# A change to a kernel

A Trainium2 kernel in raw Bass. Each change is traced through the code before it is run; then its result is given, and at the end why.

## The inputs

From the reference program:

~~~python
D_MODEL = 1024
BATCH = 1
SEQ = 512
DEPTH = 2
GRID_W = 64
CTX_LEN = 256
EPS = 1e-6
ROPE_BASE = 10000.0
CHUNK = 64
GLA_HEADS = 4
GLA_DK = D_MODEL // 16
GLA_DV = D_MODEL // 8
GLA_RANK = 16
GLA_TAU = 16.0
MLSTM_HEADS = 4
MLSTM_DH = D_MODEL // 8
MIX_WIDTH = GLA_HEADS * GLA_DV + MLSTM_HEADS * MLSTM_DH
EVEN_SIZES = (GLA_HEADS * GLA_DK, GLA_HEADS * GLA_DK, GLA_HEADS * GLA_DV, GLA_HEADS * GLA_DV, 2 * GLA_RANK,
              MLSTM_HEADS * MLSTM_DH, MLSTM_HEADS * MLSTM_DH, MLSTM_HEADS * MLSTM_DH, MLSTM_HEADS * MLSTM_DH,
              4 * MLSTM_HEADS)
EVEN_IN = sum(EVEN_SIZES)
NA_HEADS = 16
NA_DH = D_MODEL // NA_HEADS
NA_WIN_H = 8
NA_WIN_W = 16
D_FF = ((8 * D_MODEL // 3 + 255) // 256) * 256
FFN_CONV = 3
kernel_name = 'hybrid_gla_mlstm_natten_convffn_dit'
_drawn_inputs = setup_inputs
def setup_inputs(seed: int = 0) -> dict:
    key = jax.random.key(seed)
    ks = jax.random.split(key, 24)
    n_even = (DEPTH + 1) // 2
    n_odd = DEPTH // 2
    D = D_MODEL
    nrm = lambda k, shape, s: jax.random.normal(k, shape, jnp.float32) * s
    in_gate_b = nrm(ks[12], (n_even, 2, 1, MLSTM_HEADS), 0.1)
    fg_gate_b = jnp.linspace(3.0, 6.0, MLSTM_HEADS, dtype=jnp.float32)[None, None, None, :] + nrm(ks[13], (n_even, 2, 1, MLSTM_HEADS), 0.1)
    return {
        'x': nrm(ks[0], (BATCH, SEQ, D), 1.0),
        'c': nrm(ks[1], (BATCH, D), 1.0),
        'ctx': nrm(ks[2], (BATCH, CTX_LEN, D), 1.0),
        'c_ctx': nrm(ks[3], (D,), 1.0),
        'mod_w': nrm(ks[4], (DEPTH, D, 6 * D), 0.5 * D ** -0.5),
        'mod_b': nrm(ks[5], (DEPTH, 6 * D), 0.02),
        'norm_mix_w': 1.0 + nrm(ks[6], (DEPTH, D), 0.02),
        'norm_ffn_w': 1.0 + nrm(ks[7], (DEPTH, D), 0.02),
        'ev_w_in': nrm(ks[8], (n_even, D, EVEN_IN), D ** -0.5),
        'ev_w_out': nrm(ks[9], (n_even, MIX_WIDTH, D), MIX_WIDTH ** -0.5),
        'gla_a_up': nrm(ks[10], (n_even, 2, GLA_RANK, GLA_HEADS * GLA_DK), GLA_RANK ** -0.5),
        'gla_a_bias': nrm(ks[11], (n_even, 2, GLA_HEADS * GLA_DK), 0.1),
        'gla_norm_w': 1.0 + nrm(ks[14], (n_even, GLA_DV), 0.02),
        'ml_gate_bias': jnp.concatenate([in_gate_b, fg_gate_b], axis=2),
        'ml_norm_w': 1.0 + nrm(ks[15], (n_even, MLSTM_DH), 0.02),
        'na_w_qkv': nrm(ks[16], (n_odd, D, 3 * D), D ** -0.5),
        'na_w_out': nrm(ks[17], (n_odd, D, D), D ** -0.5),
        'na_rpb': nrm(ks[18], (n_odd, NA_HEADS, 2 * NA_WIN_H - 1, 2 * NA_WIN_W - 1), 0.05),
        'ffn_w_up': nrm(ks[19], (DEPTH, D, 2 * D_FF), D ** -0.5),
        'ffn_conv_w': nrm(ks[20], (DEPTH, FFN_CONV, D_FF), FFN_CONV ** -0.5),
        'ffn_conv_b': nrm(ks[21], (DEPTH, D_FF), 0.02),
        'ffn_w_down': nrm(ks[22], (DEPTH, D_FF, D), D_FF ** -0.5),
        'final_norm_w': 1.0 + nrm(ks[23], (D,), 0.02),
    }
def setup_inputs(seed=0):
    import zlib
    import numpy as np
    out = dict(_drawn_inputs(seed))
    spreads = {}
    factors = {'norm_mix_w': 6.264,
     'norm_ffn_w': 6.066,
     'gla_a_bias': 8.0,
     'gla_norm_w': 8.0,
     'ml_norm_w': 63.519,
     'na_rpb': 64.0,
     'ffn_conv_b': 8.0,
     'final_norm_w': 8.293}
    for name, (base, spread) in spreads.items():
        noise = np.random.default_rng([zlib.crc32(name.encode()), seed]).standard_normal(out[name].shape)
        drawn = base * np.exp(spread * noise) if base else spread * noise
        out[name] = __import__('jax').numpy.asarray(drawn.astype(out[name].dtype))
    for name, factor in factors.items():
        out[name] = (out[name] * factor).astype(out[name].dtype)
    return out
~~~

## The kernel

This version passes the check below. Parts that the changes do not touch are left out, as marked.

~~~python
from contextlib import ExitStack, contextmanager
import numpy as np
import concourse.bass as bass
from concourse import mybir
ALU = mybir.AluOpType
ACT = mybir.ActivationFunctionType
AX_X = mybir.AxisListType.X
F32 = mybir.dt.float32
F32R = mybir.dt.float32r
P = 128
D = 1024
KT = D // P
N_CTX, N_LAT = 256, 512
N_TOK = N_CTX + N_LAT
CTX, LAT = slice(0, N_CTX), slice(N_CTX, N_TOK)
TILES = N_TOK // P
# ... lines 17 to 22 left out
GLA_PAIRS = HEADS // 2
GLA_TAU = 16.0
NA_HEADS, NA_DH = 16, 64
NA_WIN_W = 16
NA_TILES = N_LAT // P
NA_SLOTS = 6
N_NA = NA_HEADS // 2 * NA_TILES
D_FF = ((8 * D // 3 + 255) // 256) * 256
# ... lines 31 to 36 stand in the diff
S_V = N_FIRST
S_OUT0 = N_IN + N_V
STEPS = TILES
P1_SLOTS = 2 * STEPS
P1_FIRST, P1_STEPS = N_FIRST, 8 * KT
P2_SLOTS = 2 * TILES
CX_BEHIND = 3
P2_FIRST, P2_STEPS = N_FIRST + 8, 8 * KT
# ... lines 45 to 63 left out
NEG = -1e30
V_NMIX, V_NFFN, V_NFIN = 0, 16, 32
# ... lines 66 to 71 left out
V_N = V_CCOL + 2 * KT
# ... lines 73 to 92 left out
def mod_of(s):
    if s < S_UP0:
        return MOD_FIRST + s
    turn, place = (s - S_UP0) // 4, (s - S_UP0) % 4
    first = MOD_FIRST + S_UP0
    return 8 * KT + 3 * turn + place - 1 if place else first + turn
# ... lines 99 to 104 left out
        self.sem, self.base, self.k, self.per, self.i = sem, 0, 0, 0, 0
    def count(self):
        return self.base + self.k + self.per * self.i if self.per else self.base + self.k
class Part:
    def __init__(self, whole, base):
        self.whole, self.base = whole, base
    def at(self, n):
        return self.whole.sem, self.base + n
# ... lines 113 to 115 left out
    def one(self, signal):
        signal.k += 1
        self.newest = signal
        return signal.sem, 1
    def last(self):
        return self.newest.sem, self.newest.count()
# ... lines 122 to 132 left out
def build(nc, xT, start_d, vecs, consts_d, rope_d, reset_d, a_up_d, na_bias_d, c_rows, weights, rows_d, outT):
    ctx = ExitStack()
    with ctx:
        SB0 = 16512
        T = N_TOK * 4
        place = [SB0]
        def at(name, shape, off, dt=F32):
            assert off % 32 == 0
            return nc.alloc_sbuf_tensor_at(name, shape, dt, offset=off)
# ... lines 142 to 157 left out
        vec = take("vec", [P, V_N])
# ... lines 159 to 185 left out
        fout = at("fout", [P, KT, N_LAT], ar + 5 * T)
# ... lines 187 to 262 left out
        ps = ctx.enter_context(nc.psum_tensor("ps", [P, 8, 512], F32))
# ... lines 264 to 276 left out
        hi_ready, lo_ready, block_used = map(sem, ("hi_ready", "lo_ready", "block_used"))
# ... lines 278 to 282 left out
        act_own, dve_own, pool_own = map(sem, ("act_own", "dve_own", "pool_own"))
        ones_ready, c_ready, pre_ready = map(sem, ("ones_ready", "c_ready", "pre_ready"))
        norm_root, norm_rt, norm_spread = map(sem, ("norm_root", "norm_rt", "norm_spread"))
# ... lines 286 to 291 left out
        acc_added, sq_ready_n, sq_summed, t_ready, u_hi, u_lo = map(sem, (
# ... lines 293 to 306 left out
        norm = [Norm(n, direct) for n, direct in enumerate(DIRECT)]
# ... lines 308 to 357 left out
        ORDER = [list(range(TILES)), [1, 0, 5, 4, 3, 2]]
        UNITS = [(n, z, ORDER[z][n]) for n in range(TILES) for z in range(2)]
# ... lines 360 to 452 left out
        def _(sp):
            sp.dma_start(vec[:, :], vecs).then_inc(vec_loaded.sem, 16)
            sp.dma_start(ident[:, :], consts_d[:, 0:P]).then_inc(ident_loaded.sem, 16)
            sp.dma_start(c_both[:, :, :], c_rows).then_inc(c_loaded.sem, 16)
            def load(r, i, used, least, turn=4):
                if used is not None:
                    sp.wait_ge(used.sem, least + 4 * i)
                src = weights[r] if isinstance(i, int) else \
                    weights[bass.ds(i * turn + r, 1), :, :].rearrange("a p n -> (a p) n")
                sp.dma_start(raw[:, r % 4, :], src).then_inc(raw_loaded[r % 4].sem, 16)
            def run(a, b, used, least):
                turns = (b - a) // 4
                if turns > 1:
                    with sp.Fori(0, turns) as i:
# ... lines 467 to 471 left out
            def load_scale(k):
                sp.dma_start(start_w[:, 0, k, :], start_d[:, 0, k, :]).then_inc(sc_loaded[k].sem, 16)
            def load_x(j):
                sp.dma_start(h[:, 2 * j:2 * j + 2, :], xT[:, 2 * j:2 * j + 2, :]).then_inc(x_loaded[j].sem, 16)
            def load_shift(j):
                sp.dma_start(start_w[:, 1, 2 * j:2 * j + 2, :], start_d[:, 1, 2 * j:2 * j + 2, :])\
                  .then_inc(sh_loaded[j].sem, 16)
            def load_scales(j):
                sp.dma_start(start_w[:, 0, 4 + 2 * j:6 + 2 * j, :], start_d[:, 0, 4 + 2 * j:6 + 2 * j, :])\
# ... lines 481 to 499 left out
            sp.wait_ge(mod_done.sem, SC_ROWS)
            sp.wait_ge(start_columns.sem, SC_TURNED)
            sp.dma_start(rope[:, :, :], rope_d).then_inc(const_loaded.sem, 16)
            sp.dma_start(sel[:, :, :], consts_d[:, P:2 * P].rearrange("p (a b) -> p a b", a=2)).then_inc(const_loaded.sem, 16)
            sp.dma_start(cmask[:, :, :], consts_d[:, 2 * P:6 * P].rearrange("p (a b) -> p a b", a=4)).then_inc(const_loaded.sem, 16)
            sp.dma_start(reset[:, :, :], reset_d).then_inc(const_loaded.sem, 16)
            sp.dma_start(aup[:, :, :], a_up_d).then_inc(const_loaded.sem, 16)
            for s in range(2, 4):
                load(raw_index(s), 0, lo_ready, s - 1)
                load(raw_index(s) + 1, 0, mod_done, SC_ROWS + s - 1)
            with sp.Fori(0, (S_MIX - 4) // 4) as i:
                for s in range(4, 8):
                    load(raw_index(s), i, lo_ready, s - 1, turn=8)
                    load(raw_index(s) + 1, i, mod_done, SC_ROWS + s - 1, turn=8)
            for s in range(S_MIX, S_MIX + 4):
                if s % 2 == 0:
                    load(raw_index(s), 0, lo_ready, S_MIX - 1 + (s - S_MIX) // 2)
# ... lines 517 to 524 stand in the diff
        def _(pool):
            own = Own(pool)
            pool.memset(ones[:, :], 1.0).then_inc(*own.one(ones_ready))
            pool.memset(epsc[:, :], EPS).then_inc(*own.one(ones_ready))
            def low(s, i):
                pool.wait_ge(*own.last())
                pool.wait_ge(hi_ready.sem, s_count(s, i))
                w = split_of(s)
# ... lines 533 to 544 left out
            def weigh(un):
                (n, z, i), b = UNITS[un], un % 2
# ... lines 547 to 553 left out
                pool.tensor_copy(mdec[:, b, :], mqs[:, b, :, end]).then_inc(*own.one(pool_own))
                pool.wait_ge(*own.last())
                pool.tensor_tensor(mqs[:, b, :, :], mqs[:, b, :, :], mqk[:, 0:HEADS, tile(i)], ALU.mult)\
                    .then_inc(*own.one(mqs_ready))
            weigh(0)
            for un in range(len(UNITS)):
                if un + 1 < len(UNITS):
# ... lines 561 to 572 left out
                                           u[:, 0:HEADS, 0, tile(t)].bitcast(F32), ALU.subtract).then_inc(*own.one(g_lo))
            low(S_OUT0 + 1, 0)
            blocks(own.loop, {lo_ready: 4}, S_MIX - S_OUT0 - 2, lambda n, i: low(S_OUT0 + 2 + n, i))
            begin = S_MIX
            for s0 in S_RINGS:
                blocks(own.loop, {lo_ready: 4}, s0 - begin, lambda n, i: low(begin + n, i))
                for s in range(s0, s0 + 11):
# ... lines 580 to 585 stand in the diff
            def high(s, i=0):
                if isinstance(i, int):
                    if s + 4 * i >= S_END:
                        return
                act.wait_ge(*own.last())
                raw_s = raw_index(s)
                act.wait_ge(raw_loaded[raw_s % 4].sem, 16 * (raw_s // 4 + 1) + 4 * raw_turn(s) * i)
                if s >= 2:
                    act.wait_ge(block_used.sem, s_count(used_before(s) - 1, i))
                act.activation(split_of(s)[:, 0, :], raw[:, raw_s % 4, :], ACT.Copy).then_inc(*own.one(hi_ready))
            act.wait_ge(vec_loaded.sem, 16)
            act.activation(vec[:, V_CCOL:V_CCOL + 2 * KT], vec[:, V_CCOL:V_CCOL + 2 * KT], ACT.Silu)\
# ... lines 598 to 600 left out
            def square(q, k, toks, updated):
# ... lines 602 to 608 left out
                act.activation(dst, h[:, k, toks], ACT.Square).then_inc(*own.one(q.sq_ready.whole))
# ... lines 610 to 613 left out
            def root(q, toks):
                first = toks.start // P
                act.wait_ge(ones_ready.sem, 2)
                act.wait_ge(*q.sq_summed.at(KT - q.direct + 1))
                act.wait_ge(*own.last())
                act.activation(rt[:, first:], ps[:, q.cx_bank, 2 * first:2 * TILES:2], ACT.Sqrt, bias=epsc[:, 0:1],
                               scale=1.0 / D).then_inc(*own.one(norm_root))
            def normalise(q, B, toks, permute=False):
                root(q, toks)
                if B is not None:
                    high_parts(q, B, toks, range(KT), permute)
            def high_parts(q, B, toks, ks, permute=False):
                for k in ks:
                    act.wait_ge(*q.t_ready.at(k + 1))
                    act.wait_ge(*own.last())
                    if toks != LAT and not permute:
                        act.activation(u[:, k, 0, CTX], q.nt[:, k % 2, CTX], ACT.Identity, bias=B(k, 1))\
                           .then_inc(*own.one(act_own))
                    dst, src = u[:, k, 0, LAT], q.nt[:, k % 2, LAT]
                    if permute:
                        act.activation(src, src, ACT.Identity, bias=B(k, 0)).then_inc(*own.one(act_own))
                        act.wait_ge(*own.last())
                        act.activation(dst.rearrange("p (g r c) -> p r g c", g=8, c=8),
                                       src.rearrange("p (r g c) -> p r g c", g=8, c=8), ACT.Copy)\
                           .then_inc(*own.one(q.hi_ready.whole))
                    else:
                        act.activation(dst, src, ACT.Identity, bias=B(k, 0)).then_inc(*own.one(q.hi_ready.whole))
            def scaled_high(q, k):
                act.wait_ge(*own.last())
                if k == 0:
                    act.activation(v_b[:, :, 0, V_SHIFT], modm[:, 3 * KT:4 * KT, :], ACT.Copy).then_inc(*own.one(act_own))
                for n, (row, toks, r) in enumerate(scaled_parts(k, 0)):
                    act.activation(row, h[:, k, toks], ACT.Copy, scale=amod[:, 1, k, r:r + 1])\
                       .then_inc(*own.one(q.hi_ready.whole if n == 2 else act_own))
# ... lines 648 to 665 left out
            root(norm[0], all_tokens)
# ... lines 667 to 670 left out
            act.activation(shrow[0:2, 0:512], ps[0:2, 3, :], ACT.Copy).then_inc(*own.one(act_own))
            act.activation(shrow[0:2, 512:1024], ps[0:2, 4, :], ACT.Copy).then_inc(*own.one(start_rows))
# ... lines 673 to 675 left out
            act.activation(shrow[0:2, 0:256], ps[0:2, 7, 0:256], ACT.Copy).then_inc(*own.one(start_rows))
            high_parts(norm[0], shift(0, 0), all_tokens, range(2, KT))
            def log_sigmoid_parts(parts, rows, out_signal):
# ... lines 679 to 682 left out
                for src, to in parts:
                    act.activation(to[0:rows, :], to[0:rows, :], ACT.Exp, scale=-1.0).then_inc(*own.one(act_own))
# ... lines 685 to 687 left out
            def decay_taken(zp):
                b = 3 + 2 * (zp % 2)
                act.wait_ge(apre_done.sem, zp + 1)
                for t, bank, w in ((LAT, b, N_LAT), (CTX, b + 1, N_CTX)):
                    act.wait_ge(*own.last())
                    act.activation(cum[:, zp, t], ps[:, bank, 0:w], ACT.Identity,
                                   bias=vec[:, V_ABIAS + zp:V_ABIAS + zp + 1]).then_inc(*own.one(apre_taken))
# ... lines 695 to 698 left out
            def rows_evict():
                act.wait_ge(rows_done.sem, 2)
                for row, b, col in ((rA, 3, 0), (rB, 5, 1)):
                    for t, bank, w in ((LAT, b, N_LAT), (CTX, b + 1, N_CTX)):
                        act.wait_ge(*own.last())
                        act.activation(row[:, t], ps[0:64, bank, 0:w], ACT.Identity,
                                       bias=vec[0:64, V_GATEB + col:V_GATEB + col + 1]).then_inc(*own.one(rows_taken))
            def decay_exps(zp):
                act.wait_ge(cum_ready.sem, zp + 1)
                act.wait_ge(*own.last())
                act.activation(qd[:, zp, :], cum[:, zp, :], ACT.Exp, scale=1.0 / GLA_TAU).then_inc(*own.one(act_own))
                act.activation(kd[:, zp, :], cum[:, zp, :], ACT.Exp, scale=-1.0 / GLA_TAU).then_inc(*own.one(act_own))
# ... lines 711 to 716 left out
            def row_exps():
# ... lines 718 to 721 left out
                act.activation(rB[:, :], rB[:, :], ACT.Exp, scale=-1.0).then_inc(*own.one(row_exp))
# ... lines 723 to 726 left out
            def evict(n):
# ... lines 728 to 731 left out
                if n == 0:
                    act.activation(small[:, CTX], cx, ACT.Copy).then_inc(*own.one(cx_took))
                    act.activation(small[:, LAT], lat, ACT.Copy).then_inc(*own.one(in_act_took))
                elif n <= 12:
                    dst = gqk[:, n - 1, :] if n <= 4 else mqk[:, n - 5, :]
                    half = GLA_DK // 2 if n <= 4 else ML_DH // 2
                    act.activation(dst[:, CTX], cx, ACT.Copy, scale=q_scale(n)).then_inc(*own.one(cx_took))
# ... lines 739 to 769 left out
            for b in range(N_V):
# ... lines 771 to 792 left out
                for i in range(0, TILES, 2):
# ... lines 794 to 797 left out
                    act.activation(out, src, ACT.Copy).then_inc(*own.one(v_act))
                act.wait_ge(block_used.sem, S_V + b + 1)
                high(S_V + b + 2)
            def states_decayed(s, c):
# ... lines 802 to 805 left out
                for z in range(2):
                    for p in range(GLA_PAIRS):
                        act.activation(gS[:, z, c, p, :], gT[:, z, p, :], ACT.Copy,
                                       scale=gdec[:, 2 * z + p, before(s, z, c):before(s, z, c) + 1])\
# ... lines 810 to 854 left out
            def scaled(which, i, turn):
                dst, done = ((gt, g_scaled), (ml_t, m_scaled))[which]
                act.wait_ge(rms_ready.sem, turn)
                act.wait_ge(*own.last())
                for hd in range(HEADS):
                    act.activation(dst[:, i, hd, :], dst[:, i, hd, :], ACT.Copy,
                                   scale=rms[:, stat(which, i), hd:hd + 1])\
# ... lines 862 to 865 left out
            for un, (n, z, i) in enumerate(UNITS):
# ... lines 867 to 896 left out
                if un == 10:
                    act.wait_ge(u_half.sem, 1)
                    for t in range(TILES - 1):
                        act.wait_ge(g_gated.sem, t + 1)
                        act.activation(u[:, 0:HEADS, 0, tile(t)], gt[:, t, :, :], ACT.Copy).then_inc(*own.one(g_hi))
# ... lines 902 to 909 left out
            def m_high(t):
                act.wait_ge(m_gated.sem, FINISH.index(t) + 1)
                act.activation(u[:, HEADS:KT, 0, tile(t)], ml_t[:, t, :, :], ACT.Copy).then_inc(*own.one(m_hi))
# ... lines 913 to 924 left out
            def late_square(q, k, toks, updated, added):
# ... lines 926 to 928 left out
                act.activation(q.sq[:, k % 2, toks], h[:, k, toks], ACT.Square).then_inc(*own.one(q.sq_ready.whole))
            def late_root(q, a, b, summed):
                act.wait_ge(*q.sq_summed.at(summed))
                act.wait_ge(*own.last())
                act.activation(rt[:, a:b], ps[:, q.cx_bank, 2 * a:2 * b:2], ACT.Sqrt, bias=epsc[:, 0:1],
                               scale=1.0 / D).then_inc(*own.one(norm_root))
            def context_high(q, B, ks):
                for k in ks:
                    act.wait_ge(*q.t_ready.at(KT + k + 1))
                    act.wait_ge(*own.last())
                    act.activation(u[:, k, 0, CTX], q.nt[:, k % 2, CTX], ACT.Identity, bias=B(k, 1))\
                       .then_inc(*own.one(q.hi_ready.whole))
            def feed_forward(q, layer, s_up, s_down, toks):
                lo, w = (0, CW) if layer == 0 else (L0C, N_LAT)
                cv = V_CONV + layer * FT * 4
                def up(n, i):
# ... lines 945 to 950 left out
                    if n % 2 == 0:
# ... lines 952 to 969 left out
                        act.activation(conv[:, par, lo:lo + w], apad[:, par, lo + 1:lo + 1 + w], ACT.Identity,
                                       bias=c(3), scale=c(1)).then_inc(*own.one(q.c_ready))
# ... lines 972 to 1016 left out
                def late_high(kx):
# ... lines 1018 to 1027 left out
                    act.activation(hsp[:, k % 2, 0, LAT], hid_at(0, kx, 0, LAT), ACT.Copy).then_inc(*own.one(q.hh_ready))
# ... lines 1029 to 1060 left out
            root(norm[1], all_tokens)
            act.wait_ge(norm_spread.sem, norm[1].turn)
            act.wait_ge(*own.last())
            act.activation(rt_row[:, CTX], ps[:, norm[1].cx_bank, 0:N_CTX], ACT.Copy).then_inc(*own.one(act_own))
            act.activation(rt_row[:, LAT], ps[:, 6, :], ACT.Copy).then_inc(*own.one(row_ready))
# ... lines 1066 to 1070 left out
            def qk(n, i, first):
# ... lines 1072 to 1078 left out
                if n < KT:
                    turned = ((slice(0, N_LAT - 64), lat[:, 64:N_LAT]), (slice(N_LAT - 64, N_LAT), lat[:, 0:64]))
                    for to, src in turned:
                        act.activation(naq[:, n, to], src, ACT.Copy, scale=NA_DH ** -0.5)\
                           .then_inc(*own.one(qk_taken if to.stop == N_LAT else act_own))
                else:
                    act.activation(nak[:, n - KT, 0:HALF], lat[:, 0:HALF], ACT.Copy).then_inc(*own.one(act_own))
                    act.activation(nak[:, n - KT, HALF:N_TOK], key_bank(n), ACT.Copy).then_inc(*own.one(qk_taken))
# ... lines 1087 to 1090 left out
            def exponentials(p):
                for e in range(2 * p, 2 * p + 2):
                    x = e % NA_SLOTS
                    act.wait_ge(s_biased.sem, e + 1)
                    act.activation(nas[:, x, :], nas[:, x, :], ACT.Exp, bias=nast[:, x, 0:1], scale=-1.0,
# ... lines 1096 to 1111 left out
            for cg in range(2):
# ... lines 1113 to 1117 left out
                for i in range(0, TILES, 2):
                    act.wait_ge(nav_done.sem, TILES * cg + i + 1)
                    act.wait_ge(*own.last())
                    act.activation(nav[:, i, 512 * cg:512 * cg + 512], ps[:, i, :], ACT.Copy).then_inc(*own.one(nav_act))
                act.wait_ge(block_used.sem, S_V1 + 4 * cg + 4)
                high(S_V1 + 4 * cg + 5)
            for p in range(N_NA + 4):
# ... lines 1125 to 1129 left out
                if 2 <= p < N_NA + 2:
# ... lines 1131 to 1133 left out
                    for e in range(2 * p - 4, 2 * p - 2):
                        act.wait_ge(p_turned.sem, e + 1)
                        act.activation(nap[:, g % 2, e % 2, :, p % 2, :],
                                       ps[:, 4 + e % 2, :].rearrange("p (a b) -> p a b", a=4), ACT.Copy)\
                           .then_inc(*own.one(pt_ready))
                if p >= 7 and p % 4 == 3:
                    m = (p - 7) // 4
                    act.wait_ge(o_done.sem, 2 * m + 2)
                    for n, (out, hi, lo) in enumerate(tokens_of(m)):
                        act.activation(hi, out, ACT.Copy).then_inc(*own.one(y_hi if n else act_own))
            def half_high(q, B, half, k):
                t = HALVES[half]
                act.wait_ge(*q.t_ready.at(KT * half + k + 1))
                act.wait_ge(*own.last())
                act.activation(uf[:, k, 0, in_lat(t)], q.nt[:, k % 2, t], ACT.Identity, bias=B(k, 0))\
                   .then_inc(*own.one(q.hi_ready.whole))
            def half_square(q, f, half, k):
                late_square(q, k, HALVES[half], f.out_updated.at(4 * half + k + 1), k + 1 if half and k >= 6 else k - 2)
            def second_out_projection(q, f):
# ... lines 1153 to 1172 left out
                for k in range(KT):
                    half_high(q, shift(1, 3), 0, k)
                    if k in (3, 5):
                        half_square(q, f, 1, 6 if k == 3 else 7)
                late_root(q, 4, 6, 4)
                for k in range(KT):
                    half_high(q, shift(1, 3), 1, k)
                high(S_UP1 + 4)
# ... lines 1181 to 1187 stand in the diff
            def modulate(s, i):
                r, m, cols = 2 * s + 1, mod_of(s), mod_columns(s)
                c = c_both
                dve.wait_ge(raw_loaded[r % 4].sem, 16 * (r // 4 + 1) + 32 * i)
                if own.newest:
                    dve.wait_ge(*own.last())
                for col in range(cols - 1, -1, -1):
                    out = modm[:, m, col:col + 1] if isinstance(i, int) else \
                        modm[:, bass.ds(i * (1 if cols == 2 else 3) + m, 1), col:col + 1].rearrange("p a b -> p (a b)")
                    dve.scalar_tensor_tensor(out=raw[:, r % 4, :] if col == 0 else left[:, :], in0=raw[:, r % 4, :],
                                             scalar=1.0, in1=c[:, col, :], op0=ALU.mult, op1=ALU.mult,
                                             accum_out=out).then_inc(*own.one(mod_done if col == 0 else pre_ready))
            def take_mod(a, b):
                dve.wait_ge(*own.last())
                bias = vec[:, V_MODB + a:V_MODB + b].unsqueeze(2).to_broadcast([P, b - a, 2])
                dve.tensor_tensor(modm[:, a:b, :], modm[:, a:b, :], bias, ALU.add).then_inc(*own.one(dve_own))
            def norm_scale(idx):
# ... lines 1205 to 1207 left out
                w = vec[:, w0:w0 + KT].unsqueeze(2).to_broadcast([P, KT, 2])
                dve.wait_ge(*own.last())
                dve.scalar_tensor_tensor(out=amod[:, idx, :, :], in0=modm[:, sc:sc + KT, :], scalar=1.0, in1=w,
                                         op0=ALU.add, op1=ALU.mult).then_inc(*own.one(dve_own))
            def add_squares(q, k, toks):
                dve.wait_ge(*q.sq_ready.at(k + 1))
                dve.wait_ge(*own.last())
                dve.tensor_tensor(q.acc[:, toks], q.acc[:, toks], q.sq[:, k % 2, toks], ALU.add)\
                   .then_inc(*own.one(q.acc_added.whole))
            def inverse(q, toks):
                first = toks.start // P
                dve.wait_ge(norm_root.sem, q.turn)
                dve.wait_ge(*own.last())
                dve.reciprocal(rt[:, first:], rt[:, first:]).then_inc(*own.one(norm_rt))
            def scaled_low(q, k):
                dve.wait_ge(*q.hi_ready.at(k + 1))
# ... lines 1224 to 1226 left out
                                      v_b[:, :, 0, V_SHIFT].bitcast(F32), ALU.subtract).then_inc(*own.one(dve_own))
                for n, ((hi, t, r), (lo, _, _)) in enumerate(zip(scaled_parts(k, 0), scaled_parts(k, 1))):
                    dve.scalar_tensor_tensor(out=lo, in0=h[:, k, t], scalar=amod[:, 1, k, r:r + 1],
                                             in1=hi.bitcast(F32), op0=ALU.mult, op1=ALU.subtract)\
                       .then_inc(*own.one(q.lo_ready.whole if n == 2 else dve_own))
            def normalise(q, idx, B, toks, permute=False):
                inverse(q, toks)
# ... lines 1234 to 1240 stand in the diff
                                                 op0=ALU.mult, op1=ALU.mult).then_inc(*own.one(q.t_ready.whole))
                    return
                operand(q, idx, B, LAT, 0, spread[0], permute)
            def operand(q, idx, B, t, r, spread, permute):
                done = KT * r
                for k in range(KT + 1):
                    if k < KT:
                        dve.wait_ge(*own.last())
                        dve.scalar_tensor_tensor(out=q.nt[:, k % 2, t], in0=h[:, k, t],
                                                 scalar=amod[:, idx, k, r:r + 1], in1=spread,
                                                 op0=ALU.mult, op1=ALU.mult).then_inc(*own.one(q.t_ready.whole))
                    if k >= 1:
                        e = k - 1
                        dve.wait_ge(*q.hi_ready.at(done + e + 1))
                        dve.wait_ge(*own.last())
                        src, hi, dst = q.nt[:, e % 2, t], u[:, e, 0, t].bitcast(F32), u[:, e, 1, t]
                        if permute:
                            grid = lambda x: x.rearrange("p (g r c) -> p r g c", g=8, c=8)
                            dve.tensor_tensor(grid(dst), src.rearrange("p (r g c) -> p r g c", g=8, c=8),
                                              grid(hi), ALU.subtract).then_inc(*own.one(q.lo_ready.whole))
                        else:
                            dve.scalar_tensor_tensor(out=dst, in0=src, scalar=B(e, r), in1=hi, op0=ALU.add,
                                                     op1=ALU.subtract).then_inc(*own.one(q.lo_ready.whole))
            def half_operand(q, idx, B, half, spread, ends=None):
                t = HALVES[half]
                for k in range(KT + 1):
                    if k < KT:
                        dve.wait_ge(*own.last())
                        dve.scalar_tensor_tensor(out=q.nt[:, k % 2, t], in0=h[:, k, t], scalar=amod[:, idx, k, 0:1],
                                                 in1=spread, op0=ALU.mult, op1=ALU.mult)\
                           .then_inc(*own.one(q.t_ready.whole))
                    if k >= 1:
                        e = k - 1
                        dve.wait_ge(*q.hi_ready.at(KT * half + e + 1))
                        dve.wait_ge(*own.last())
                        dve.scalar_tensor_tensor(out=uf[:, e, 1, in_lat(t)], in0=q.nt[:, e % 2, t], scalar=B(e, 0),
                                                 in1=uf[:, e, 0, in_lat(t)].bitcast(F32), op0=ALU.add,
                                                 op1=ALU.subtract).then_inc(*own.one(q.lo_ready.whole))
                    if ends is not None and k in (3, 5):
                        ends(6 if k == 3 else 7)
            def late_add(q, k, toks, squared):
                dve.wait_ge(*q.sq_ready.at(squared))
                dve.wait_ge(*own.last())
                dve.tensor_tensor(q.acc[:, toks], q.acc[:, toks], q.sq[:, k % 2, toks], ALU.add)\
                   .then_inc(*own.one(q.acc_added.whole))
            def late_inverse(a, b, turn):
                dve.wait_ge(norm_root.sem, turn)
# ... lines 1288 to 1291 left out
            def scale_of(k):
                dve.wait_ge(sc_loaded[min(k, 4)].sem, 16)
                dve.wait_ge(*own.last())
                for col in (1, 0):
                    dve.scalar_tensor_tensor(out=start_w[:, 0, k, :] if col == 0 else left[:, :],
                                             in0=start_w[:, 0, k, :], scalar=1.0, in1=c_both[:, col, :],
                                             op0=ALU.mult, op1=ALU.mult, accum_out=modm[:, KT + k, col:col + 1])\
                       .then_inc(*own.one(mod_done if col == 0 else pre_ready))
                dve.wait_ge(*own.last())
                dve.scalar_tensor_tensor(out=amod[:, 0, k, :], in0=modm[:, KT + k, :], scalar=sc_one[:, k:k + 1],
                                         in1=vec[:, V_NMIX + k:V_NMIX + k + 1].to_broadcast([P, 2]),
                                         op0=ALU.add, op1=ALU.mult).then_inc(*own.one(dve_own))
            def first_operand(q, B):
                spread = {0: ps[:, 6, :], 1: ps[:, q.cx_bank, 0:N_CTX]}
                dve.wait_ge(norm_root.sem, q.turn)
# ... lines 1307 to 1310 left out
                dve.wait_ge(norm_spread.sem, q.turn)
                for k in range(KT + 1):
                    if k < KT:
                        dve.wait_ge(*own.last())
                        for t, r in ((CTX, 1), (LAT, 0)):
                            dve.scalar_tensor_tensor(out=q.nt[:, k % 2, t], in0=h[:, k, t],
                                                     scalar=amod[:, 0, k, r:r + 1], in1=spread[r],
                                                     op0=ALU.mult, op1=ALU.mult)\
                               .then_inc(*own.one(q.t_ready.whole if r == 0 else dve_own))
                    if k == SC_ROWS - 1:
# ... lines 1321 to 1327 left out
                        dve.tensor_tensor(amod[:, 0, SC_ROWS:KT, :], modm[:, KT + SC_ROWS:2 * KT, :],
                                          vec[:, V_NMIX + SC_ROWS:V_NMIX + KT].unsqueeze(2).to_broadcast([P, n, 2]),
                                          ALU.mult).then_inc(*own.one(dve_own))
                    if k == 1:
                        dve.wait_ge(start_columns.sem, SH_TURNED)
                        dve.tensor_tensor(modm[:, 0:KT, :], ps[:, 3, 0:2 * KT].rearrange("p (k r) -> p k r", r=2),
                                          vec[:, V_MODB:V_MODB + KT].unsqueeze(2).to_broadcast([P, KT, 2]), ALU.add)\
                           .then_inc(*own.one(sh_ready))
                    if k >= 1:
                        e = k - 1
                        dve.wait_ge(*q.hi_ready.at(e + 1))
                        dve.wait_ge(*own.last())
                        for t, r in ((CTX, 1), (LAT, 0)):
                            dve.scalar_tensor_tensor(out=u[:, e, 1, t], in0=q.nt[:, e % 2, t], scalar=B(e, r),
                                                     in1=u[:, e, 0, t].bitcast(F32), op0=ALU.add, op1=ALU.subtract)\
                               .then_inc(*own.one(q.lo_ready.whole if r == 0 else dve_own))
            dve.memset(modm[:, :, :], 0.0).then_inc(*own.one(dve_own))
            dve.wait_ge(vec_loaded.sem, 16)
            dve.tensor_scalar(sc_one[:, :], vec[:, V_MODB + KT:V_MODB + 2 * KT], 1.0, None, ALU.add)\
# ... lines 1347 to 1357 left out
            def running_sum(zp):
# ... lines 1359 to 1367 left out
                else:
                    dve.tensor_tensor_scan(cum[:, zp, ::-1], reset[:, 0, N_TOK:0:-1], log[:, ::-1], 0.0,
                                           ALU.mult, ALU.add).then_inc(*own.one(cum_ready))
            def turned(n):
# ... lines 1372 to 1376 left out
                dve.scalar_tensor_tensor(out=dst, in0=ps[:, n % 2, :], scalar=q_scale(n), in1=rope[:, cos, :],
                                         op0=ALU.mult, op1=ALU.mult).then_inc(*own.one(in_dve_took))
                dve.wait_ge(*own.last())
                dve.scalar_tensor_tensor(out=xs[:, :], in0=xs[:, :], scalar=q_scale(n), in1=rope[:, sin, :],
                                         op0=ALU.mult, op1=ALU.mult).then_inc(*own.one(dve_own))
                dve.wait_ge(*own.last())
                dve.tensor_tensor(dst, dst, xs[:, :], ALU.add).then_inc(*own.one(xs_used))
            def decayed(zp):
                dve.wait_ge(dec_exp.sem, zp + 1)
                dve.wait_ge(*own.last())
                dve.tensor_tensor(qd[:, zp, :], qd[:, zp, :], gqk[:, zp % 2, :], ALU.mult).then_inc(*own.one(dve_own))
# ... lines 1388 to 1400 left out
            def rows_sums():
# ... lines 1402 to 1409 left out
                dve.tensor_tensor_scan(rB[32:64, ::-1], reset[32:64, 1, N_TOK:0:-1], rI[32:64, ::-1], 0.0,
                                       ALU.mult, ALU.add).then_inc(*n)
# ... lines 1412 to 1445 left out
            def rows_weights():
# ... lines 1447 to 1453 left out
                dve.tensor_scalar(rP[:, :], rP[:, :], -1.0, None, ALU.mult).then_inc(*own.one(row_args))
# ... lines 1455 to 1480 left out
            def states_added(s, c):
# ... lines 1482 to 1486 left out
                for z in range(2):
                    cc = c if z == 0 else 1 - c
                    for p in range(GLA_PAIRS):
                        new = ps[:, 5 + cc, 256 * z + P * p:256 * z + P * p + P]
                        done = own.one(gT_ready if z and p else dve_own)
                        if s or c:
                            x = before(s, z, c)
                            dve.scalar_tensor_tensor(out=gT[:, z, p, :], in0=gT[:, z, p, :],
                                                     scalar=gdec[:, 2 * z + p, x:x + 1], in1=new,
                                                     op0=ALU.mult, op1=ALU.add).then_inc(*done)
# ... lines 1497 to 1505 left out
            for s in range(STEPS):
                states_added(s, 0)
                dve.wait_ge(ga_done.sem, s + 1)
                for z in range(2):
                    dve.wait_ge(*own.last())
                    dve.tensor_tensor(gsc[:, z, :, :, :], pairs(z),
                                      cmask[:, z, :].unsqueeze(1).unsqueeze(1).to_broadcast([P, 2, GLA_PAIRS, P]),
                                      ALU.mult).then_inc(*own.one(gsc_ready))
# ... lines 1514 to 1533 left out
            def numerators(un):
# ... lines 1535 to 1550 left out
                for hd in range(HEADS):
                    dst, src, w = ml_t[:, i, hd, :], out(hd, 0, ML_DH), mden[:, hd // 2, hd % 2:hd % 2 + 1]
                    last = own.one(mh_taken if hd == HEADS - 1 else dve_own)
                    if FRESH[un]:
                        dve.tensor_scalar(dst, src, w, None, ALU.mult).then_inc(*last)
# ... lines 1556 to 1570 left out
            def inverted(turn, a, b):
                dve.wait_ge(rms_root.sem, turn)
                dve.wait_ge(*own.last())
                dve.reciprocal(rms[:, a:b, :], rms[:, a:b, :]).then_inc(*own.one(rms_ready))
            def gated(which, i, bank, turn):
                y, w, f, done, ready = ((gt, V_GLAN, 0, g_gated, g_turned), (ml_t, V_MLN, HEADS, m_gated, m_turned))[which]
                dve.wait_ge(ready.sem, turn)
                dve.wait_ge(in_act_took.sem, P2_FIRST + f + HEADS)
                dve.wait_ge(*own.last())
                dve.scalar_tensor_tensor(out=y[:, i, :, :], in0=ps[:, bank, :].rearrange("p (a b) -> p a b", a=HEADS),
                                         scalar=vec[:, w:w + 1], in1=gates[:, f:f + HEADS, tile(i)],
                                         op0=ALU.mult, op1=ALU.mult).then_inc(*own.one(done))
            for un, (n, z, i) in enumerate(UNITS):
# ... lines 1584 to 1600 left out
                dve.tensor_tensor(msc[:, b, :, :], ps[:, 3, :].rearrange("p (a b) -> p a b", a=HEADS), mD[:, b, :, :],
                                  ALU.mult).then_inc(*own.one(msc_ready))
# ... lines 1603 to 1640 left out
            def add_out(q, s0, layer, toks):
                for m in range(N_OUT):
# ... lines 1643 to 1652 left out
                    if layer == 0:
                        dve.scalar_tensor_tensor(out=h[:, m, CTX], in0=cx_bank(m),
                                                 scalar=gate_of(layer, 2, m, 1), in1=h[:, m, CTX],
                                                 op0=ALU.mult, op1=ALU.add).then_inc(*own.one(dve_own))
                    dve.scalar_tensor_tensor(out=h[:, m, LAT], in0=ps[:, m % 2, :], scalar=gate_of(layer, 2, m, 0),
                                             in1=h[:, m, LAT], op0=ALU.mult, op1=ALU.add)\
                       .then_inc(*own.one(q.out_updated.whole))
# ... lines 1660 to 1836 left out
            def biased(p):
                j = p % NA_TILES
                dve.wait_ge(bias_loaded[j].sem, 16 * (p // NA_TILES + 1))
                for e in range(2 * p, 2 * p + 2):
# ... lines 1841 to 1844 left out
                    dve.tensor_tensor_reduce(out=nas[:, x, :], in0=ps[:, score_bank(p, par), :], in1=nab[:, j, par, :],
                                             scale=-1.0, scalar=-NEG, op0=ALU.add, op1=ALU.min,
# ... lines 1847 to 1906 left out
        def _(pe):
# ... lines 1908 to 1931 left out
            def normalise(q, toks):
                sums(q, toks)
                spread(q, toks)
# ... lines 1935 to 1945 left out
            def late_spread(turn, a, b, bank):
                pe.wait_ge(norm_rt.sem, turn)
                for i in range(a, b):
                    mm = pe.matmul(ps[:, bank, tile(i - a)], rt[:, i:i + 1].to_broadcast([P, P]), ident[:, :],
                                   start=True, stop=True)
                mm.then_inc(*own.one(norm_spread))
# ... lines 1952 to 2203 left out
            def ml_outputs(un):
# ... lines 2205 to 2216 left out
                if un >= 1:
                    pe.wait_ge(mh_taken.sem, un)
                    pe.wait_ge(mC_ready.sem, min(un, len(UNITS) - 2))
# ... lines 2220 to 2247 left out
            for un in range(len(UNITS)):
# ... lines 2249 to 2261 left out
                else:
                    pe.wait_ge(mC_ready.sem, len(UNITS) - 2)
# ... lines 2264 to 2336 left out
            def feed_forward(q, n, layer, s_up, s_down, toks):
# ... lines 2338 to 2395 left out
                def last_down(b):
# ... lines 2397 to 2401 left out
                    for mm_ in range(2):
                        down_part(b, 1, mm_, True, False).then_inc(*own.one(q.row_done.whole))
                    for mm_ in range(2, M_GROUP):
                        down_part(b, 0, mm_, True, False)
                        down_part(b, 1, mm_, True, False)\
                            .then_inc(*own.one(q.row_done.whole if mm_ == 2 or layer == 0 else block_used))
# ... lines 2408 to 2431 left out
                for b in range(FT - N_LATE, FT):
# ... lines 2433 to 2435 left out
                    if b == FT - N_LATE + 1:
                        late_spread(q.norm.turn, N_CTX // P, TILES, 6)
# ... lines 2438 to 2440 left out
            for n in range(2, N_QK):
# ... lines 2442 to 2444 left out
                if n < KT:
# ... lines 2446 to 2448 left out
                    if n == 3:
                        late_spread(norm[2].turn + 1, 0, N_CTX // P, norm[2].cx_bank)
# ... lines 2451 to 2475 left out
            def turn(p):
# ... lines 2477 to 2507 left out
            for p in range(N_NA + 3):
# ... lines 2509 to 2516 left out
                if 2 <= p < N_NA + 2:
                    turn(p - 2)
# ... lines 2519 to 2521 left out
                if p >= 4 and p % 2 == 0:
                    values(p // 2 - 2)
            out_last(0, range(4, KT - 1))
            out_last(1, range(0, 3))
            out_last(0, range(KT - 1, KT))
            out_last(1, range(3, KT))
            out_projection(ffn[1], S_OUT1, 1)
            out_halves(ffn[1], norm[3])
            feed_forward(ffn[1], norm[3], 1, S_UP1, S_DOWN1, LAT)
            normalise(norm[4], LAT)
def rope_table():
    pos = np.arange(N_LAT)
    row, col = (pos // GRID_W).astype(np.float32), (pos % GRID_W).astype(np.float32)
    out = np.zeros((P, 4, N_LAT), np.float32)
    for a, dh in enumerate((GLA_DK, ML_DH)):
        n = dh // 4
        inv = (np.float32(10000.0) ** (-np.arange(n, dtype=np.float32) / np.float32(n))).astype(np.float32)
        ang = np.concatenate([row[:, None] * inv, col[:, None] * inv], axis=-1).astype(np.float32)
        d = np.arange(P) % dh
        sign = np.where(d < dh // 2, -1.0, 1.0).astype(np.float32)
# ... lines 2542 to 2582 left out
def kernel(**inputs):
# ... lines 2584 to 2590 left out
    at = np.concatenate([[0], np.cumsum(sizes)])
# ... lines 2592 to 2624 left out
    vecs[:, V_NFIN:V_NFIN + KT] = by_part(g["final_norm_w"])
# ... lines 2626 to 2649 left out
~~~

## The check

Each version is built for the chip and then run in the instruction-level simulator with its race detector on. The run must end, and the outputs must be finite and agree with the reference within bounds. A version can fail by a data race, a semaphore race, a deadlock, NaN or inf, wrong values, a read of memory that it has not written, or a refusal by the build. The simulator fills memory that was never written with NaN and refuses most reads of bytes that still belong to an earlier tile.

## Change 1, to the kernel above

~~~diff
--- before.py
+++ after.py
@@ -31,6 +31,7 @@
 FT = D_FF // P
 M_GROUP = 4
 BLOCK = 1024
+POOL_ROWS = 3
 RAW_SLOTS, SPLIT_SLOTS = 4, 2
 N_IN, N_V, N_OUT, N_UP, N_DOWN, N_QK = 21, 8, 8, 2 * FT, FT, 16
 N_FIRST = 5
@@ -517,8 +518,11 @@
                 else:
                     load(raw_index(s), 0, mod_done, S_MIX + SC_ROWS - 1 + (s - S_MIX) // 2)
             run(raw_index(S_MIX + 4), raw_index(S_END), lo_ready, S_MIX + 1)
-            for k in range(KT):
-                sp.wait_ge(*norm[4].t_ready.at(k + 1))
+            for k in (3, 0, 4, 5, 1, 6, 7, 2):
+                if k < POOL_ROWS:
+                    sp.wait_ge(pool_own.sem, len(UNITS) + k + 1)
+                else:
+                    sp.wait_ge(*norm[4].t_ready.at(k - POOL_ROWS + 1))
                 sp.dma_start(outT[:, k, :], fout[:, k, :]).then_inc(out_stored.sem, 16)
             sp.wait_ge(out_stored.sem, 16 * KT)
         @block.gpsimd
@@ -580,6 +584,11 @@
                     low(s, 0)
                 begin = s0 + 11
             blocks(own.loop, {lo_ready: 4}, S_END - begin, lambda n, i: low(begin + n, i))
+            q = norm[4]
+            pool.wait_ge(*q.hi_ready.at(POOL_ROWS + 1))
+            for k in range(POOL_ROWS):
+                pool.wait_ge(*own.last())
+                pool.tensor_tensor(fout[:, k, :], fout[:, k, :], q.nt[:, 0, LAT], ALU.mult).then_inc(*own.one(pool_own))
         @block.scalar
         def _(act):
             own = Own(act)
@@ -1181,7 +1190,16 @@
                 high(S_UP1 + 5)
             second_out_projection(norm[3], ffn[1])
             feed_forward(ffn[1], 1, S_UP1, S_DOWN1, LAT)
-            normalise(norm[4], None, LAT)
+            def weighted(q, k):
+                act.wait_ge(*own.last())
+                act.activation(fout[:, k, :], h[:, k, LAT], ACT.Copy, scale=vec[:, V_NFIN + k:V_NFIN + k + 1])\
+                   .then_inc(*own.one(q.hi_ready.whole))
+            weighted(norm[4], 0)
+            weighted(norm[4], 1)
+            root(norm[4], LAT)
+            weighted(norm[4], 2)
+            act.wait_ge(norm_spread.sem, norm[4].turn)
+            act.activation(norm[4].nt[:, 0, LAT], ps[:, 6, :], ACT.Copy).then_inc(*own.one(norm[4].hi_ready.whole))
         @block.vector
         def _(dve):
             own = Own(dve)
@@ -1234,7 +1252,7 @@
                 dve.wait_ge(norm_spread.sem, q.turn)
                 spread = {0: ps[:, 6, :], 1: ps[:, q.cx_bank, 0:N_CTX]}
                 if idx is None:
-                    for k in range(KT):
+                    for k in range(POOL_ROWS, KT):
                         dve.wait_ge(*own.last())
                         dve.scalar_tensor_tensor(out=fout[:, k, :], in0=h[:, k, LAT],
                                                  scalar=vec[:, V_NFIN + k:V_NFIN + k + 1], in1=spread[0],
~~~

### Trace

1. The hunks in order.
   - A constant `POOL_ROWS = 3` is added.
   - The SP output loop takes rows in the order 3,0,4,5,1,6,7,2. Rows below 3 wait on `pool_own`, the others on `norm[4].t_ready`.
   - GpSimd gains three in-place multiplies on `fout[:, k, :]` by `q.nt[:, 0, LAT]`, after a wait on `norm[4].hi_ready`.
   - ACT drops `normalise(norm[4], None, LAT)`. It gains `weighted` for k = 0, 1, 2 (reads `h`, `vec`; writes `fout`), `root`, and a copy of PSUM bank 6 into `nt`.
   - The DVE final loop now covers k = 3..7.

2. Removed ACT work. `normalise(q, None, toks)` calls `root(q, toks)` and skips `high_parts` because `B is not None` is false. The replacement calls `root(norm[4], LAT)` itself. The waits on `ones_ready` and `sq_summed`, and the `norm_root` increment, therefore survive. `late_root` and `late_inverse` are not involved, and no turn number changes.

3. DVE counts. `range(POOL_ROWS, KT)` gives k = 3,4,5,6,7, each adding one to `q.t_ready.whole`: base+1 to base+5. SP waits `t_ready.at(k - POOL_ROWS + 1)`: k=3 gives 1, k=5 gives 3, k=7 gives 5. Each equals the row's own increment, so the last is reachable. DVE waits on `own.last()` before each, so the counts come in row order.

4. `hi_ready` counts. `weighted` adds one for each of k = 0, 1, 2, and the bank 6 copy adds a fourth. Pool waits `hi_ready.at(POOL_ROWS + 1)`, which is base+4. All four increments come from ACT, and base+4 needs every one, so it does not matter that the final copy lacks an `own.last()` wait. Is the base of `norm[4].hi_ready` right, since the old code never used it? The `Norm` class is left out. `norm[4]` is the last norm, so no later base can be shifted by the new increments.

5. `pool_own` counts. `weigh(un)` prints one increment of `pool_own`, on `pool.tensor_copy(mdec[:, b, :], ...)`. `UNITS` has 6 × 2 = 12 entries; `weigh(0)` is printed and the loop guard `un + 1 < len(UNITS)` covers the rest. That is 12, and the new multiplies bring 13, 14, 15. SP waits 12+k+1 = 13, 14, 15 for k = 0, 1, 2. Could an unseen increment let SP pass early? Some Pool lines are left out; the printed ones agree exactly with 12, and the printed `low` chain counts on `lo_ready`.

6. Deadlock. ACT does `weighted` 0 and 1, then `root`, needing `sq_summed` from PE. PE's `normalise(norm[4], LAT)` calls `sums`, then `spread`, which needs DVE's reciprocal after `norm_root`. DVE's `inverse` needs only ACT's root. ACT's later wait on `norm_spread` therefore follows root, with no return edge. Pool finishes its `low` calls before waiting, and no feed-forward work stands after its wait. SP's first wait is for row 3 from DVE and then row 0 from Pool; neither producer waits on SP. No cycle appears.

7. New reads of `h`. `weighted(q, 0)` reads `h[:, 0, LAT]` with only `act.wait_ge(*own.last())`. Who orders it after DVE's last update? The squares feeding `norm[4]` read the final `h` on ACT, and the old code went straight from `feed_forward` to `root`, so those squares lie inside `feed_forward`. `square` takes an `updated` argument for that purpose. Its wait lines, and the `feed_forward` calls, are left out. ACT squaring every row earlier in its stream would already have waited for all updates. DVE does not write `h` afterwards in the printed final code.

8. New writes to `fout`. It sits at `ar + 5 * T` and spans 8 × 512 × 4 = 16384 bytes. Rows 0 and 1, the first 4096 bytes, are now written before `sq_summed` is met. Could an older arena tenant still be in use? Tenants read by the down projection are finished once PE has signalled the rows that DVE then added. The Trainium skill's TensorE page says matmuls complete in program order. Whether `sq` or `acc` shares those bytes is in left-out lines, so no failure can be shown there.

9. `nt[:, 0, LAT]`. ACT writes it in full over the latent columns before Pool reads it, closed by the `hi_ready` wait. The earlier `half_operand` reads on DVE precede the whole second feed-forward in DVE's own stream. Its address is left out.

10. Legality.
   - Pool's operands `fout` and `nt` are both SBUF, so the skill's ban on GpSimd in PSUM is respected; that is why ACT copies the spread first.
   - Pool's in-place multiply uses identical input and output patterns.
   - `ACT.Copy` with a per-partition `scale` AP is a form an ACTIVATE accepts.
   - `vec[:, V_NFIN + k]` was loaded at the start, and ACT waited on `vec_loaded`.
   - The arithmetic is (h·w)·spread, the same product DVE computes.

11. Bank 6. ACT reads `ps[:, 6, :]` after `norm_spread`, and DVE reads it as `spread[0]` after the same signal. Are these ordered? No printed wait separates them. The skill's PSUM page says that on silicon two engines reading one bank and quadrant at once raise `PSUM_COLLISION`, reads against reads included. This is a real hazard on the chip. In the check, the race detector looks for conflicting accesses. Both accesses only read the bytes, PE's write is ordered before both by `norm_spread`, and no later PE write to bank 6 is printed. Whether the simulator models a read-read bank conflict is not established, so the point stays open as the main risk.

12. Output DMAs. Rows 0 to 2 are stored after their own Pool increment and rows 3 to 7 after their DVE increment; the rows are disjoint. The total `16 * KT` is still eight DMAs.

13. Weighing. Counts, order, values and operands close: 4 `hi_ready`, 5 `t_ready`, and `pool_own` 13 to 15. The riskiest new access is ACT's read of bank 6 beside DVE's reads. As memory accesses they are two reads after an ordered write, so the printed data dependencies hold. If the checker enforces the silicon's bank rule for reads, the failure would be a PSUM conflict. The early `fout` rows come second, resting on unseen placement. The forecast is a narrow pass.

Verdict before the run: it passes the check (chance of passing: 57 in 100).

### Result

The version failed with a data race.

~~~text
PsumBankConflict: PSUM bank conflict (core 0): DVE READ(ps) and the earlier Activation READ(ps) both use PSUM bank 6, partitions 0-31, and nothing orders them: the earlier instruction is Activation instruction #1175 and engine DVE is only synchronized with Activation instructions through #1173.
Prior Instruction I-3748 : ACT Activation wait:S[norm_spread]>=7 out=[dt.float32@later_norm_nt_73_set+256:[[1536, 128], [1, 512]]] in=[dt.float32@ps_set+3072:[[4096, 128], [1, 512]], 0, 1, 0] func=ActivationFunctionType.Copy  update:S[u_hi]++1
Current Instruction I-6632 : DVE TensorScalarPtr wait:S[norm_rt]>=7 out=[dt.float32@fout_75_set+1536:[[4096, 128], [1, 512]]] in=[dt.float32@h_49_set+2560:[[6144, 128], [1, 512]], dt.float32@vec_56_set+35:[[336, 128], [1, 1]], dt.float32@ps_set+3072:[[4096, 128], [1, 512]]] op0=AluOpType.mult reverse0=False op1=AluOpType.mult reverse1=False apply_transpose=False is_tensor_scalar_addr=False is_scalar_tensor_tensor=True is_tensor_tensor_scan=False negate_second_output=False  update:S[t_ready]++1
~~~

## Trying a fix

Step 11 found this fault: Activation #1175 is the bank 6 copy, #1173 the root, and the DVE instruction is row 3 (`fout` offset 1536). The repair can order the copy before DVE's reads; a DVE wait on `hi_ready` gives that without holding ACT or Pool behind DVE.

~~~diff
--- before.py
+++ after.py
@@ -1253,4 +1253,5 @@
                 spread = {0: ps[:, 6, :], 1: ps[:, q.cx_bank, 0:N_CTX]}
                 if idx is None:
+                    dve.wait_ge(*q.hi_ready.at(POOL_ROWS + 1))
                     for k in range(POOL_ROWS, KT):
                         dve.wait_ge(*own.last())
~~~

The fourth `hi_ready` increment comes from the bank 6 copy, so every DVE read follows it. The copy needs only `norm_spread`, already reached after DVE's reciprocal, so no cycle arises, and no count changes. What remains is the base of `norm[4].hi_ready`, the unprinted place of `nt` and the unprinted tenants around `fout`: the early rows 0 and 1 or Pool's multiplies could hide a second fault. A pass is likely. Chance of passing: 85 in 100.

The patched version passed the check.

The run confirms that the `hi_ready` wait orders ACT's copy of bank 6 before DVE's reads, and that the count and the early `fout` rows give no second fault in the check; the patched version was not run on a chip. It cures the fault. Given up is the overlap of DVE's first rows with that copy, and with `weighted(norm[4], 2)` where that is still running; the split of rows stays whole.

## Why change 1 failed

The rule that decides the case stands on the Trainium skill's PSUM page: two engines that use one bank and quadrant at the same time collide, reads against reads included. ACT and DVE were both released by `norm_spread`, and neither waited for the other. In the kernel before change 1, DVE alone read bank 6 here. The page measured `PSUM_COLLISION` and wrong data for overlapping ScalarE and VectorE reads, so a chip would be harmed whenever the reads overlap.

The trace in hindsight. Step 11 found the exact pair and quoted the rule, then set it aside: "the race detector looks for conflicting accesses. Both accesses only read the bytes". It gave no source for the view that only accesses with a write conflict in the check, and left open whether the simulator models a read-read bank conflict. With two waits on one `norm_spread` count and a rule that includes reads against reads, a failure was the better forecast. Step 13 then let the closed counts outweigh this one open hazard.

Step 9 closed ACT's overwrite of `nt` only by saying that earlier DVE reads "precede the whole second feed-forward". A chain that closes it, with the wait in PE's `spread` left out of the print, is DVE's `dve.wait_ge(*own.last())` in `inverse`, its `norm_rt` increment, PE's spread and ACT's `norm_spread` wait. The recounts in steps 3 to 5 agree with the pass of the patched version, which leaves those counts as they were: 5 `t_ready`, 4 `hi_ready`, `pool_own` 13 to 15.

To carry over. When a change gives an engine a new access to a PSUM bank, read or write, check what orders it against every other engine's access to that bank and quadrant; two reads that nothing orders can collide just as a read and a write can, and a wait of both on one semaphore count does not order them.
